# A change to a kernel

A Trainium2 kernel in raw Bass. Each change is traced through the code before it is run; then its result is given, and at the end why.

## The inputs

From the reference program:

~~~python
D_MODEL = 1024
BATCH = 1
SEQ = 256
DEPTH = 2
N_A_LAYERS = DEPTH // 2
N_B_LAYERS = DEPTH - N_A_LAYERS
A_HEADS = 4
A_QK_DIM = D_MODEL // 2 // A_HEADS
A_V_DIM = D_MODEL // A_HEADS
A_CHUNK = 64
GATE_SOFTCAP = 15.0
A_IN_DIM = 2 * A_HEADS * A_QK_DIM + 2 * A_HEADS * A_V_DIM + 2 * A_HEADS
B_GROUPS = ((128, 1), (512, 4), (2048, 16))
N_GROUPS = len(B_GROUPS)
B_HEAD_DIM = 64
B_HEADS = D_MODEL // B_HEAD_DIM
B_BLOCK = 128
REL_BUCKETS = 32
REL_MAX_DIST = 2048
D_FF = 2816
CONV_WIDTH = 3
EPS = 1e-6
kernel_name = "yoco_mlstm_dilated_attn_convffn"
_drawn_inputs = setup_inputs
def setup_inputs(seed: int = 0) -> dict:
    key = jax.random.key(seed)
    ks = jax.random.split(key, 20)
    f32 = jnp.float32
    nrm = lambda k, s, sc: jax.random.normal(k, s, f32) * sc
    att_w = N_GROUPS * B_HEADS * B_HEAD_DIM
    return {
        "x": nrm(ks[0], (BATCH, SEQ, D_MODEL), 1.0),
        "a_norm_g": 1.0 + nrm(ks[1], (N_A_LAYERS, D_MODEL), 0.02),
        "a_w_in": nrm(ks[2], (N_A_LAYERS, D_MODEL, A_IN_DIM), D_MODEL ** -0.5),
        "a_b_if": jnp.concatenate([nrm(ks[3], (N_A_LAYERS, A_HEADS), 0.1),
                                   3.0 + 3.0 * jax.random.uniform(ks[4], (N_A_LAYERS, A_HEADS), f32)], axis=-1),
        "a_hnorm_g": 1.0 + nrm(ks[5], (N_A_LAYERS, A_HEADS, A_V_DIM), 0.02),
        "a_w_out": nrm(ks[6], (N_A_LAYERS, A_HEADS * A_V_DIM, D_MODEL), (A_HEADS * A_V_DIM) ** -0.5),
        "kv_norm_g": 1.0 + nrm(ks[7], (D_MODEL,), 0.02),
        "w_kv": nrm(ks[8], (D_MODEL, 2 * att_w), D_MODEL ** -0.5),
        "b_norm_g": 1.0 + nrm(ks[9], (N_B_LAYERS, D_MODEL), 0.02),
        "b_w_q": nrm(ks[10], (N_B_LAYERS, D_MODEL, att_w), D_MODEL ** -0.5),
        "b_w_out": nrm(ks[11], (N_B_LAYERS, B_HEADS * B_HEAD_DIM, D_MODEL), (B_HEADS * B_HEAD_DIM) ** -0.5),
        "rel_bias": nrm(ks[12], (REL_BUCKETS, N_GROUPS * B_HEADS), 0.5),
        "f_norm_g": 1.0 + nrm(ks[13], (DEPTH, D_MODEL), 0.02),
        "f_w_up": nrm(ks[14], (DEPTH, D_MODEL, 2 * D_FF), D_MODEL ** -0.5),
        "f_conv_w": nrm(ks[15], (DEPTH, CONV_WIDTH, 2 * D_FF), CONV_WIDTH ** -0.5),
        "f_conv_b": nrm(ks[16], (DEPTH, 2 * D_FF), 0.01),
        "f_w_down": nrm(ks[17], (DEPTH, D_FF, D_MODEL), D_FF ** -0.5),
        "final_norm_g": 1.0 + nrm(ks[18], (D_MODEL,), 0.02),
    }
def setup_inputs(seed=0):
    import zlib
    import numpy as np
    out = dict(_drawn_inputs(seed))
    spreads = {}
    factors = {'a_hnorm_g': 4.619,
     'kv_norm_g': 8.0,
     'b_norm_g': 8.0,
     'f_norm_g': 2.861,
     'f_conv_b': 5.929,
     'final_norm_g': 2.901}
    for name, (base, spread) in spreads.items():
        noise = np.random.default_rng([zlib.crc32(name.encode()), seed]).standard_normal(out[name].shape)
        drawn = base * np.exp(spread * noise) if base else spread * noise
        out[name] = __import__('jax').numpy.asarray(drawn.astype(out[name].dtype))
    for name, factor in factors.items():
        out[name] = (out[name] * factor).astype(out[name].dtype)
    return out
~~~

## The kernel

This version passes the check below. Parts that the changes do not touch are left out, as marked.

~~~python
from contextlib import ExitStack
import concourse.bass as bass
import numpy as np
from concourse import mybir
P = 128
D = 1024
S = 256
KD = D // P
NT = S // P
CW = 256
SLOT = KD * CW
RING = 3
AH, DK, DV = 4, 128, 256
FF = 2816
KF = FF // P
PAIRS = FF // CW
NG, BH, DH = 3, 16, 64
HB = CW // DH
NHB = BH // HB
EPS = 1e-6
CAP = 15.0
BUCKETS, MAXD = 32, 2048
GROUPS = ((128, 1), (512, 4), (2048, 16))
DIST = 384
MASKED = -1e30
DOWN_K = ((0, 8), (8, 16), (16, 22))
U_IN, U_AOUT = 0, 12
U_UP0, U_DOWN0 = 16, 38
U_QKV, U_BOUT = 50, 86
U_UP1, U_DOWN1 = 90, 112
U_END = 124
T_IN, T_AOUT = 0, 12
T_UP0, T_DOWN0 = 16, 38
T_QKV, T_BOUT = 42, 78
T_UP1, T_DOWN1 = 82, 104
E_UP0, E_QKV, E_UP1, E_END = 24, 68, 140, 184
FB = (2, 3, 0, 1)
V_A, V_KV, V_B, V_F0, V_F1, V_FIN, V_HN = range(0, 56, 8)
V_CONV = 56
V_END = V_CONV + 2 * 4 * 2 * KF
BODY = (("q", 1), ("k", 1), ("q", 2), ("k", 2), ("v", 0), ("v", 1), ("v", 2), ("q", 0), ("k", 0))
U_BODY = 52
F32 = mybir.dt.float32
F32R = mybir.dt.float32r
ALU = mybir.AluOpType
ACT = mybir.ActivationFunctionType
def distance_tables():
    dist = 255 - np.arange(DIST)
    exact = BUCKETS // 2
    d = np.maximum(dist, 0)
    ratio = np.log(np.maximum(d, 1) / exact) / np.log(MAXD / exact)
    large = np.minimum(exact + (ratio * (BUCKETS - exact)).astype(np.int64), BUCKETS - 1)
    bucket = np.where(d < exact, d, large)
    onehot = (bucket[None, :] == np.arange(BUCKETS)[:, None]).astype(np.float32)
    mask = np.stack([np.where((dist >= 0) & (dist % dil == 0) & (dist <= win), 0.0, MASKED)
                     for win, dil in GROUPS]).astype(np.float32)
    group = np.repeat(np.eye(NG, dtype=np.float32), BH, axis=1)
    return onehot, mask, group
def build(nc, xT, vectors, b_if, a_w_in, a_w_out, w_kv, b_w_q, b_w_out, rel_bias, f_w_up,
          f_w_down, onehot, mask, group, out):
    ctx = ExitStack()
    with ctx:
        sems = {}
        def sem(name):
            sems[name] = ctx.enter_context(nc.semaphore(name))
            return sems[name]
        at = [(int(nc.sbuf_base) + 63) // 64 * 64]
        def place(name, shape, dt=F32, arena=None):
            cur = at if arena is None else arena
            n = 4
            for s in shape[1:]:
                n *= s
            t = nc.alloc_sbuf_tensor_at(name, shape, dt, offset=cur[0])
            cur[0] += (n + 63) // 64 * 64
            return t
        raw = [place(f"raw{s}", [P, SLOT]) for s in range(RING)]
        whi = [place(f"whi{s}", [P, KD, CW], F32R) for s in range(RING)]
        wlo = [place(f"wlo{s}", [P, KD, CW], F32R) for s in range(RING)]
        X = place("X", [P, KD, S])
        xsA = place("xsA", [P, KD, 2, S], F32R)
# ... lines 81 to 95 left out
        wg = place("wg", [P, KD, 2 * AH], F32, ar)
        wgh = place("wgh", [P, KD, 2 * AH], F32R, ar)
# ... lines 98 to 120 left out
        EE = place("EE", [P, AH, 384], F32, ar)
        SD = place("SD", [P, AH, 384], F32, ar)
        EB = place("EB", [P, AH, S], F32, ar)
# ... lines 124 to 135 left out
        QT = place("QT", [P, NG, 2, S], F32, ar)
        KT = place("KT", [P, NG, 2, S], F32, ar)
# ... lines 138 to 142 left out
        SB = place("SB", [P, 2, NG * S], F32, ar)
# ... lines 144 to 151 left out
        Y = place("Y", [P, KD, S], F32, ar)
        assert at[0] <= nc.sbuf_usable_end
        bank = [ctx.enter_context(nc.psum_tensor(f"bank{b}", [P, 512], F32)) for b in range(3)]
        two = [ctx.enter_context(nc.psum_tensor(f"banks{b}", [P, 1024], F32)) for b in (34, 56)]
        bank += [two[0][:, 0:512], two[0][:, 512:1024], two[1][:, 0:512], two[1][:, 512:1024]]
        bank.append(ctx.enter_context(nc.psum_tensor("bank7", [P, 512], F32)))
        bvd = nc.dram_tensor("bias_by_distance", (NG * BH, DIST), F32, kind="Internal")
        raw_in = [sem(f"raw_in{s}") for s in range(RING)]
        hi_done = [sem(f"hi_done{s}") for s in range(RING)]
        lo_done = [sem(f"lo_done{s}") for s in range(RING)]
        w_used = [sem(f"w_used{s}") for s in range(RING)]
        x_in = [sem("x_in0"), sem("x_in1")]
        v_in, c_in, g_in = sem("v_in"), sem("c_in"), sem("g_in")
        bv_out, bi_in, y_out = sem("bv_out"), [sem(f"bi_in{h}") for h in range(HB)], sem("y_out")
        consts = sem("consts")
        bt_done, bt_copied = sem("bt_done"), sem("bt_copied")
        tile_done = sem("tile_done")
        ev_done = sem("ev_done")
        x_new = sem("x_new")
        sq_done = sem("sq_done")
        acc_zero = sem("acc_zero")
        acc_done = sem("acc_done")
        xhi_done = sem("xhi_done")
        xlo_done = sem("xlo_done")
        warm = sem("warm")
        ss_done = sem("ss_done")
        root_done, rstd_done = sem("root_done"), sem("rstd_done")
        wgh_done, wgl_done, gtm_done = sem("wgh_done"), sem("wgl_done"), sem("gtm_done")
        gtt_done = sem("gtt_done")
        gates_ps, gseq, gact = sem("gates_ps"), sem("gseq"), sem("gact")
# ... lines 182 to 202 left out
        block = ctx.enter_context(nc.Block())
        def rnd(n, i=0, step=0):
            return n // RING + i * (step // RING) if step else n // RING
        def ge(eng, s, v):
            if not (isinstance(v, int) and v <= 0):
                eng.wait_ge(s, v)
        def col(c):
            return vcols[:, c:c + 1]
        def head_out(hb, h, part):
            rows = slice((h % 2) * DH, (h % 2 + 1) * DH)
            dst = aTs[rows, bass.ds(hb * 2 + h // 2, 1), part, :]\
                .rearrange("p a (b t) -> p (a b) t", b=NT)
            src = bank[(7, 4)[h // 2]][rows, (h % 2) * S:(h % 2 + 1) * S]\
                .rearrange("p (b t) -> p b t", b=NT)[:, :, ::-1]
            return dst, src
        def n_v(n):
            last, j = divmod(n - U_BODY, 27)
            return last * 18 + 2 * (j - 4)
        def conv_col(layer, tap, ch):
            return vcols[:, bass.ds(ch + (V_CONV + (4 * layer + tap) * 2 * KF), 1)]
        @block.sync
        def _(sp):
            def load(n, i, step, src, nk):
                s = n % RING
                if n >= RING:
                    sp.wait_ge(lo_done[s], rnd(n, i, step))
                sp.dma_start(raw[s][:, 0:nk * CW].rearrange("p (k c) -> p k c", c=CW),
                             src).then_inc(raw_in[s], 16)
            def cols(w, c):
                return w.rearrange("(k p) n -> p k n", p=P)[:, :, bass.ds(c, CW)]
            w_in = a_w_in[0]
            for u in range(12):
                load(U_IN + u, 0, 0, cols(w_in, u * CW), KD)
                if u == 0:
                    for half in range(2):
                        ks = slice(4 * half, 4 * half + 4)
                        sp.dma_start(X[:, ks, :], xT[:, ks, :]).then_inc(x_in[half], 16)
            for u in range(4):
                load(U_AOUT + u, 0, 0, cols(a_w_out[0], u * CW), KD)
            def ffn(layer, u_up, u_down):
                w = f_w_up[layer]
                def pair(n, i, step, p):
                    load(n, i, step, cols(w, p * CW), KD)
                    load(n + 1, i, step, cols(w, p * CW + FF), KD)
                pair(u_up, 0, 0, 0)
                with sp.Fori(0, 3) as i:
                    for j in range(3):
                        pair(u_up + 2 + 2 * j, i, 6, i * 3 + (1 + j))
                pair(u_up + 20, 0, 0, PAIRS - 1)
                wd = f_w_down[layer].rearrange("(k p) n -> p k n", p=P)
                with sp.Fori(0, 4) as i:
                    for j, (k0, k1) in enumerate(DOWN_K):
                        load(u_down + j, i, 3, wd[:, k0:k1, bass.ds(i * CW, CW)], k1 - k0)
            ffn(0, U_UP0, U_DOWN0)
            def block_unit(n, i, step, hb, kind, g):
                w = b_w_q[0] if kind == "q" else w_kv
                load(n, i, step, cols(w, hb * CW + (g + NG * (kind == "v")) * D), KD)
            block_unit(U_QKV, 0, 0, 0, "q", 0)
            block_unit(U_QKV + 1, 0, 0, 0, "k", 0)
# ... lines 262 to 269 left out
            for q in range(4):
                sp.wait_ge(yn_done, 2 * q + 2)
                sp.dma_start(out[:, 2 * q:2 * q + 2, :], Y[:, 2 * q:2 * q + 2, :])\
                    .then_inc(y_out, 16)
            sp.wait_ge(y_out, 16 * 4)
            sp.wait_ge(bv_out, 16)
        @block.gpsimd
        def _(pool):
            g = nc.gpsimd
            g.memset(ident[:], 0.0).then_inc(consts, 1)
            g.memset(sel[:], 0.0).then_inc(consts, 1)
            g.memset(ones[:], 1.0).then_inc(consts, 1)
            g.memset(epsc[:], EPS).then_inc(consts, 1)
            g.memset(onec[:], 1.0).then_inc(consts, 1)
            g.memset(gones[:], 1.0).then_inc(consts, 1)
            pool.wait_ge(consts, 6)
            g.affine_select(out=ident[:], in_=ident[:], compare_op=ALU.not_equal, fill=1.0, base=0,
                            pattern=[[-1, P]], channel_multiplier=1).then_inc(consts, 1)
            g.affine_select(out=sel[:], in_=sel[:], compare_op=ALU.not_equal, fill=1.0, base=0,
                            pattern=[[-1, AH], [0, P]], channel_multiplier=1).then_inc(consts, 1)
            def lo(n, i=0, step=0):
                s = n % RING
                pool.wait_ge(hi_done[s], rnd(n, i, step) + 1)
                g.tensor_tensor(wlo[s][:, :, :], raw[s][:, :].rearrange("p (k c) -> p k c", c=CW),
                                whi[s][:, :, :].bitcast(F32), ALU.subtract).then_inc(lo_done[s], 1)
            for n in range(U_IN, 6):
                if n % RING:
                    lo(n)
            pool.wait_ge(dm_exp, 2 * AH)
            g.affine_select(out=EE[:, :, 0:S], in_=EE[:, :, 0:S], compare_op=ALU.is_ge, fill=0.0,
                            base=0, pattern=[[0, AH], [1, S]], channel_multiplier=-1)\
                .then_inc(dm_done, 1)
            g.affine_select(out=EE[:, :, S:384], in_=EE[:, :, S:384], compare_op=ALU.is_ge,
                            fill=0.0, base=0, pattern=[[0, AH], [1, P]], channel_multiplier=-1)\
                .then_inc(dm_done, 1)
            with pool.Fori(0, (U_END - 7) // RING) as i:
                for n in (7, 8):
                    lo(n, i, RING)
        @block.scalar
        def _(act):
            a = nc.scalar
            def hi(n, i=0, step=0, k0=0, k1=KD):
                s = n % RING
                act.wait_ge(raw_in[s], (rnd(n, i, step) + 1) * 16)
                if n >= RING:
                    act.wait_ge(w_used[s], rnd(n, i, step))
                o = a.activation(whi[s][:, k0:k1, :], raw[s][:, k0 * CW:k1 * CW]
                                 .rearrange("p (k c) -> p k c", c=CW), ACT.Copy)
                if k1 == KD:
                    o.then_inc(hi_done[s], 1)
            def post(k, q, sets, i=0, dq=0):
                if q < KD:
                    act.wait_ge(x_in[k // 4], 16)
                else:
                    act.wait_ge(x_new, q + i * dq + (1 - KD))
                if q >= 2:
                    act.wait_ge(acc_done, q + i * dq - 1)
                for dst, gain in sets:
                    a.activation(dst[:, bass.ds(k, 1), 0, :], X[:, bass.ds(k, 1), :], ACT.Copy,
                                 scale=vcols[:, bass.ds(k + gain, 1)]).then_inc(xhi_done, 1)
                a.activation(sq[:, q % 2, :], X[:, bass.ds(k, 1), :].rearrange("p a t -> p (a t)"),
                             ACT.Square).then_inc(sq_done, 1)
            def warm_root():
                a.activation(wroot[:, :], epsc[:, :], ACT.Sqrt).then_inc(warm, 1)
            def root_of(s, width, b):
                act.wait_ge(ss_done, s + 1)
                if s:
                    act.wait_ge(rstd_done, s)
                a.activation(rstd[:, 0:width], bank[b][:, 0:width], ACT.Sqrt, bias=epsc[:, 0:1],
                             scale=1.0 / D).then_inc(root_done, 1)
            def gate(k):
                act.wait_ge(ev_done, 16 + k + 1)
                a.activation(sig[:, k, :], sig[:, k, :], ACT.Sigmoid).then_inc(sig_done, 1)
            def m_hi(k):
                act.wait_ge(hg_done, k + 1)
                a.activation(xsB[:, k, 0, :], hm[:, k // 2, k % 2, :], ACT.Copy)\
                    .then_inc(mhi_done, 1)
            act.dma_start(vcols[:, :], vectors).then_inc(v_in, 16)
            act.dma_start(wg[:, :, :], a_w_in[0].rearrange("(k p) n -> p k n", p=P)
                          [:, :, 12 * CW:12 * CW + 2 * AH]).then_inc(g_in, 16)
            act.dma_start(bif[:, :], b_if).then_inc(g_in, 16)
            act.dma_start(oh[:], onehot).then_inc(c_in, 16)
            act.dma_start(mk[:], mask).then_inc(c_in, 16)
            act.dma_start(gs[:], group).then_inc(c_in, 16)
            act.dma_start(rb[:], rel_bias).then_inc(c_in, 16)
            act.wait_ge(consts, 8)
            warm_root()
            hi(0)
            act.wait_ge(v_in, 16)
            for k in range(KD):
                post(k, k, ((xsA, V_A),))
            hi(1)
            root_of(0, S + NT, 7)
            hi(2)
            act.wait_ge(g_in, 32)
            a.activation(wgh[:, :, :], wg[:, :, :], ACT.Copy).then_inc(wgh_done, 1)
            for u in range(12):
                if u == 3:
                    act.wait_ge(gseq, 2)
                    a.activation(gt[:, :, :], gz[:, :, :], ACT.Tanh, scale=1.0 / CAP).then_inc(gact, 1)
                    act.wait_ge(gact, 1)
                    a.activation(gp[:, :], gt[:, 1, :], ACT.Exp, scale=-CAP).then_inc(gact, 1)
                    act.wait_ge(gact, 2)
                    a.activation(gl[:, :], gp[:, :], ACT.Ln, bias=onec[0:AH, 0:1])\
                        .then_inc(gact, 1)
                    act.wait_ge(bt_copied, 1)
                    act.dma_start(bvd.ap(), bv[:, :]).then_inc(bv_out, 16)
                    act.wait_ge(gseq, 6)
                    a.activation(gx[:, :], gd[:, :], ACT.Exp).then_inc(gates_done, 1)
                if u == 5:
                    for b in range(2):
                        act.wait_ge(eb_done, b + 1)
                        a.activation(EB[:, 2 * b:2 * b + 2, :],
                                     bank[(3, 7)[b]][:, :].rearrange("p (h t) -> p h t", h=2),
                                     ACT.Copy).then_inc(eb_copied, 1)
                    for e in range(2 * AH):
                        h, st = divmod(e, 2)
# ... lines 387 to 412 left out
            for u in range(4):
# ... lines 414 to 418 left out
                hi(U_AOUT + u + 3)
            def ffn(layer, u_up, e_up, u_down, q0, sets, s):
                f0, p0 = 4 * PAIRS * layer, PAIRS * layer
                def first_tap(p, g):
                    for c in range(2):
                        j = 2 * g + c
                        act.wait_ge(ev_done, 4 * p + (e_up + j + 1))
                        ge(act, mul_done if g else silu_done, p + p0)
                        ch = p * 2 + (KF * g + c)
                        a.activation(cb[:, j, :], ub[:, j, 2:S + 2], ACT.Identity,
                                     scale=conv_col(layer, 2, ch), bias=conv_col(layer, 3, ch))\
                            .then_inc(t1_done, 1)
                def h_hi(p):
                    act.wait_ge(mul_done, p + (p0 + 1))
                    a.activation(hs[:, bass.ds(p * 2, 2), 0, :], hb_[:, :, :], ACT.Copy)\
                        .then_inc(hhi_done, 1)
                def pair(n, p, i, step, first):
                    if first:
                        root_of(s, S, 6)
                    hi(n + 3, i, step)
                    first_tap(p, 0)
                    if not first:
                        h_hi(p - 1)
                    hi(n + 4, i, step)
                    first_tap(p, 1)
                    act.wait_ge(cB_done, 4 * p + (f0 + 2))
                    ge(act, mul_done, p + p0)
                    a.activation(gb[:, :, :], cb[:, 0:2, :], ACT.Silu).then_inc(silu_done, 1)
                pair(u_up, 0, 0, 0, True)
                with act.Fori(0, 3) as i:
                    for j in range(3):
                        pair(u_up + 2 + 2 * j, i * 3 + (1 + j), i, 6, False)
                pair(u_up + 20, PAIRS - 1, 0, 0, False)
                h_hi(PAIRS - 1)
                with act.Fori(0, 3) as i:
                    hi(u_down + 3, i, 3)
                    hi(u_down + 4, i, 3)
                    for c in range(2):
                        post(i * 2 + c, q0 + c, sets, i, 2)
                    hi(u_down + 5, i, 3)
                for n in (12, 13):
                    if u_down + n < U_END:
                        hi(u_down + n)
                warm_root()
                for k in (6, 7):
                    post(k, q0 + k, sets)
                if u_down + 14 < U_END:
                    hi(u_down + 14)
            ffn(0, U_UP0, E_UP0, U_DOWN0, 16, ((xsA, V_KV), (xsB, V_B)), 1)
            def block(i, step, last):
                n0 = U_BODY + (27 if last else 0)
                hb = NHB - 1 if last else i
                def load_bias(h):
                    src = bass.AP(bvd, (hb * HB + h) * DIST, [[1, P], [BH * DIST, NG], [1, S]])
                    act.dma_start(Bi[:, h % 2, :, :], src).then_inc(bi_in[h], 16)
                def soft(s):
                    h, tt = divmod(s, 2)
                    w = NG * P * (1 + tt)
                    act.wait_ge(nmx_done, hb * 8 + (s + 1))
                    a.activation(SB[:, s % 2, 0:w], SB[:, s % 2, 0:w], ACT.Exp,
                                 bias=nmx[:, s:s + 1], accum_out=lsum[:, s:s + 1])\
                        .then_inc(exp_done, 1)
                def v_hi(j, c):
                    if c:
                        act.wait_ge(w_used[(n0 + j) % RING], rnd(n0 + j, i, step) + 1)
                    else:
                        act.wait_ge(tile_done, hb * 9 + (T_QKV + 2 + j + 1))
                    a.activation(Vh[:, c, BODY[j][1], :], bank[(2 * (2 + j) + c) % 3][:, 0:S],
                                 ACT.Copy, scale=rstd[:, S + c:S + c + 1]).then_inc(vhi_done, 1)
                def p_hi(s):
                    h, tt = divmod(s, 2)
                    act.wait_ge(tr_done, hb * 8 + (s + 1))
                    a.activation(PTh[:, h, :, tt:2 * tt + 1, :],
                                 two[1][:, 0:NG * (1 + tt) * P]
                                 .rearrange("p (g b q) -> p g b q", g=NG, b=1 + tt), ACT.Copy)\
                        .then_inc(pthi_done, 1)
                def a_hi(h):
                    act.wait_ge(pv_done, hb * 2 + (h // 2 + 1))
                    a.activation(*head_out(hb, h, 0), ACT.Copy).then_inc(ahi_done, 1)
                act.wait_ge(bv_out, 16)
                load_bias(0)
# ... lines 500 to 529 left out
            for u in range(4):
                if u == 3:
                    warm_root()
                for c in range(2):
                    k = 2 * u + c
                    post(k, 24 + k, ((xsB, V_F1),))
                hi(U_BOUT + u + 3)
            ffn(1, U_UP1, E_UP1, U_DOWN1, 32, (), 3)
            root_of(4, S, 6)
        @block.vector
        def _(dve):
            v = nc.vector
            def lo(n, i=0, step=0, k0=0, k1=KD):
                if n % RING or n >= U_END:
                    return
                dve.wait_ge(hi_done[0], rnd(n, i, step) + 1)
                o = v.tensor_tensor(wlo[0][:, k0:k1, :],
                                    raw[0][:, k0 * CW:k1 * CW].rearrange("p (k c) -> p k c", c=CW),
                                    whi[0][:, k0:k1, :].bitcast(F32), ALU.subtract)
                if k1 == KD:
                    o.then_inc(lo_done[0], 1)
            def acc_clear(q):
                if q:
                    dve.wait_ge(ss_done, q // 8)
                v.memset(acc[:, :], 0.0).then_inc(acc_zero, 1)
                dve.wait_ge(acc_zero, q // 8 + 1)
            def post(k, q, x0, sets, i=0, dq=0):
                for m, (dst, gain) in enumerate(sets):
                    dve.wait_ge(xhi_done, x0 + m + 1 + i * (dq * len(sets)))
                    v.scalar_tensor_tensor(dst[:, bass.ds(k, 1), 1, :], X[:, bass.ds(k, 1), :],
                                           vcols[:, bass.ds(k + gain, 1)],
                                           dst[:, bass.ds(k, 1), 0, :].bitcast(F32),
                                           ALU.mult, ALU.subtract).then_inc(xlo_done, 1)
                dve.wait_ge(sq_done, q + i * dq + 1)
                ge(dve, acc_done, q + i * dq)
                v.tensor_tensor(acc[:, :], acc[:, :], sq[:, q % 2, :], ALU.add)\
                    .then_inc(acc_done, 1)
            def gated(k):
                dve.wait_ge(sig_done, k + 1)
                dve.wait_ge(hn_done, k // 2 + 1)
                hk = hm[:, k // 2, k % 2, :]
                v.scalar_tensor_tensor(hk, hk, col(V_HN + k), sig[:, k, :], ALU.mult, ALU.mult)\
                    .then_inc(hg_done, 1)
            def m_lo(k):
                dve.wait_ge(mhi_done, k + 1)
                v.tensor_tensor(xsB[:, k, 1, :], hm[:, k // 2, k % 2, :],
                                xsB[:, k, 0, :].bitcast(F32), ALU.subtract).then_inc(mlo_done, 1)
            def rstd_of(s, width):
                dve.wait_ge(root_done, s + 1)
                v.reciprocal(rstd[:, 0:width], rstd[:, 0:width]).then_inc(rstd_done, 1)
                dve.wait_ge(rstd_done, s + 1)
            def complete(c, m, n, i=0, step=0):
                if c:
                    dve.wait_ge(w_used[n % RING], rnd(n, i, step) + 1)
                else:
                    dve.wait_ge(tile_done, m + 1)
            def residual(k, c, m, n, b, i=0, step=0):
                complete(c, m, n, i, step)
                xk = X[:, bass.ds(k, 1), :].rearrange("p a t -> p (a t)")
                v.tensor_tensor(xk, xk, bank[b][:, 0:S], ALU.add).then_inc(x_new, 1)
            acc_clear(0)
            lo(0)
            dve.wait_ge(v_in, 16)
            for k in range(KD):
                dve.wait_ge(x_in[k // 4], 16)
                post(k, k, k, ((xsA, V_A),))
            rstd_of(0, S + NT)
            dve.wait_ge(wgh_done, 1)
            v.tensor_tensor(wgl[:, :, :], wg[:, :, :], wgh[:, :, :].bitcast(F32), ALU.subtract)\
                .then_inc(wgl_done, 1)
            for u in range(12):
                lo(u + 2)
                if u == 2:
                    dve.wait_ge(gates_ps, 1)
                    for tt in range(NT):
                        v.tensor_scalar(gtm[:, tt, :], bank[3][:, tt * 2 * AH:(tt + 1) * 2 * AH],
                                        rstd[:, S + tt:S + tt + 1], None, ALU.mult)\
                            .then_inc(gtm_done, 1)
                if u == 3:
# ... lines 609 to 611 left out
                    for j in range(2):
                        v.tensor_scalar(gz[:, j, :], bank[4][0:AH, j * S:(j + 1) * S],
                                        bif[:, j:j + 1], None, ALU.add).then_inc(gseq, 1)
                    dve.wait_ge(gact, 3)
                    v.tensor_tensor_scan(gn[:, :], gones[:, :], gl[:, :], 0.0, ALU.mult, ALU.add)\
# ... lines 617 to 623 left out
                    dve.wait_ge(gseq, 5)
                    v.tensor_tensor(gd[:, :], gn[:, :], gm[:, :], ALU.subtract).then_inc(gseq, 1)
                if u == 5:
                    dve.wait_ge(ct_done, 1)
                    v.tensor_copy(cS[:, :, :].rearrange("p s h -> p (s h)"),
                                  bank[4][:, 0:NT * AH]).then_inc(cs_done, 1)
                    dve.wait_ge(cs_done, 1)
                    for h in range(AH):
                        dve.wait_ge(mb_done, 2 * (h // 2) + 2)
                        m = bank[5 + h // 2][:, (h % 2) * S:(h % 2 + 1) * S]
                        v.tensor_scalar(EE[:, h, 0:S], m, cS[:, 0, h:h + 1], 0.0,
                                        ALU.subtract, ALU.max).then_inc(ee_done, 1)
                        v.tensor_scalar(EE[:, h, S:384], m[:, P:S], cS[:, 1, h:h + 1], 0.0,
                                        ALU.subtract, ALU.max).then_inc(ee_done, 1)
                if u == 6:
                    for h in range(AH):
# ... lines 640 to 686 left out
            for k in range(4, KD):
                m_lo(k)
            def outproj(u0, t0, q0, x0, sets):
                acc_clear(q0)
                for u in range(4):
                    lo(u0 + u + 2)
                    for c in range(2):
                        residual(2 * u + c, c, t0 + u, u0 + u, c)
                    for c in range(2):
                        dve.wait_ge(x_new, q0 + 2 * u + c + 1 - KD)
                        post(2 * u + c, q0 + 2 * u + c, x0 + 2 * u + c, sets)
            outproj(U_AOUT, T_AOUT, 8, 8, ((xsA, V_F0),))
            def ffn(layer, u_up, t_up, u_down, t_down, q0, x0, sets, s):
                f0, p0 = 4 * PAIRS * layer, PAIRS * layer
                def read_out(p, g, n, i, step):
                    for c in range(2):
                        j = 2 * g + c
                        complete(c, p * 2 + (t_up + g), n + g, i, step)
                        ge(dve, cB_done, 4 * p + (f0 - 4 + j + 1))
                        v.tensor_tensor(ub[:, j, 2:S + 2], bank[FB[j]][:, 0:S], rstd[:, 0:S], ALU.mult)\
                            .then_inc(ev_done, 1)
# ... lines 708 to 720 left out
                def product(p):
                    dve.wait_ge(silu_done, p + (p0 + 1))
                    dve.wait_ge(cB_done, 4 * p + (f0 + 4))
                    v.tensor_tensor(hb_[:, :, :], gb[:, :, :], cb[:, 2:4, :], ALU.mult)\
                        .then_inc(mul_done, 1)
                def h_lo(p):
                    dve.wait_ge(hhi_done, p + (p0 + 1))
                    v.tensor_tensor(hs[:, bass.ds(2 * p, 2), 1, :], hb_[:, :, :],
                                    hs[:, bass.ds(2 * p, 2), 0, :].bitcast(F32), ALU.subtract)\
                        .then_inc(hlo_done, 1)
# ... lines 731 to 754 left out
                def column(i, n, ii, step, last):
                    lo(n + 2, ii, step)
                    lo(n + 3, ii, step)
                    lo(n + 4, ii, step)
                    m = 6 if last else 0
                    for c in range(2):
                        residual(i * 2 + c, c, i + t_down, n + 2, 4 + c, ii, step)
                    for c in range(2):
                        dve.wait_ge(x_new, q0 + m + c + 1 - KD + ii * (0 if last else 2))
                        post(i * 2 + c, q0 + m + c, x0 + (m + c) * len(sets), sets, ii,
                             0 if last else 2)
# ... lines 766 to 773 left out
                def evac(j, c):
                    if j < 7 or not last:
                        read_qkv(n0 + j, i, step, hb * 9 + (2 + j), 2 + j, c, *BODY[j])
# ... lines 777 to 794 left out
                def normed(s):
                    w = NG * P * (1 + s % 2)
                    dve.wait_ge(exp_done, hb * 8 + (s + 1))
                    v.reciprocal(linv[:, s:s + 1], lsum[:, s:s + 1]).then_inc(linv_done, 1)
                    dve.wait_ge(linv_done, hb * 8 + (s + 1))
                    v.tensor_scalar(SB[:, s % 2, 0:w], SB[:, s % 2, 0:w], linv[:, s:s + 1], None,
                                    ALU.mult).then_inc(p_done, 1)
                def p_lo(s):
                    h, tt = divmod(s, 2)
                    dve.wait_ge(pthi_done, hb * 8 + (s + 1))
                    v.tensor_tensor(PTl[:, h, :, tt:2 * tt + 1, :],
                                    two[1][:, 0:NG * (1 + tt) * P]
                                    .rearrange("p (g b q) -> p g b q", g=NG, b=1 + tt),
                                    PTh[:, h, :, tt:2 * tt + 1, :].bitcast(F32), ALU.subtract)\
                        .then_inc(ptlo_done, 1)
                def a_lo(h):
                    dve.wait_ge(ahi_done, hb * HB + (h + 1))
                    dst, src = head_out(hb, h, 1)
                    v.tensor_tensor(dst, src, head_out(hb, h, 0)[0].bitcast(F32), ALU.subtract)\
                        .then_inc(alo_done, 1)
# ... lines 815 to 865 left out
                v.scalar_tensor_tensor(Y[:, k, :], X[:, k, :], col(V_FIN + k), rstd[:, 0:S],
                                       ALU.mult, ALU.mult).then_inc(yn_done, 1)
        @block.tensor
        def _(pe):
            t_ = nc.tensor
            def three(ps, hi_w, lo_w, hi_x, lo_x, first, last):
                t_.matmul(ps, hi_w, hi_x, start=first, stop=False)
                t_.matmul(ps, hi_w, lo_x, start=False, stop=False)
                return t_.matmul(ps, lo_w, hi_x, start=False, stop=last)
            def unit(n, xs, banks, i=0, step=0, ks=(0, KD), ktot=KD, wait_bank=(), k_wait=None, skip=0,
                     token_major=False):
                s = n % RING
                pe.wait_ge(lo_done[s], rnd(n, i, step) + 1)
                k0, k1 = ks
                order = [(k, c) for k in range(k0, k1) for c in range(2)] if k_wait else \
                    [(k, c) for c in range(2) for k in range(k0, k1)]
                order = [(k, c) for k, c in order if k >= skip]
                for k, c in order:
                    if k_wait and c == 0:
                        k_wait(k)
                    if k == k0 and c < len(wait_bank) and wait_bank[c] is not None:
                        ge(pe, *wait_bank[c])
                    cs = slice(c * P, (c + 1) * P)
                    first, last = k == 0, k == ktot - 1
                    kk = k - k0
                    if token_major:
                        ps = bank[banks[c]][:, 0:CW]
                        t_.matmul(ps, xs[:, k, 0, cs], whi[s][:, kk, :], start=first, stop=False)
                        t_.matmul(ps, xs[:, k, 0, cs], wlo[s][:, kk, :], start=False, stop=False)
                        mm = t_.matmul(ps, xs[:, k, 1, cs], whi[s][:, kk, :], start=False,
                                       stop=last)
                    else:
                        mm = three(bank[banks[c]][:, 0:S], whi[s][:, kk, cs], wlo[s][:, kk, cs],
                                   xs[:, k, 0, :], xs[:, k, 1, :], first, last)
                    if (k, c) == order[-1]:
                        mm.then_inc(w_used[s], 1)
                    elif last:
                        mm.then_inc(tile_done, 1)
            def sums(s, b, tokens):
                pe.wait_ge(acc_done, 8 * (s + 1))
                mm = t_.matmul(bank[b][:, 0:S], ones[:], acc[:, :], start=True, stop=True)
                if tokens:
                    for tt in range(NT):
                        mm = t_.matmul(bank[b][:, S + tt:S + tt + 1], acc[:, tt * P:(tt + 1) * P],
                                       ones[:, 0:1], start=True, stop=True)
                mm.then_inc(ss_done, 1)
            pe.wait_ge(consts, 8)
            for u in range(12):
                t = 2 * u
                waits = [(ev_done, t + c - 2) for c in range(2)]
                unit(U_IN + u, xsA, [t % 3, (t + 1) % 3], wait_bank=waits,
                     k_wait=(lambda k: pe.wait_ge(xlo_done, k + 1)) if u == 0 else None,
                     token_major=4 <= u < 8)
                if u == 0:
                    sums(0, 7, True)
                if u == 1:
                    pe.wait_ge(wgl_done, 1)
                    for tt in range(NT):
                        ps = bank[3][:, tt * 2 * AH:(tt + 1) * 2 * AH]
                        ts_ = slice(tt * P, (tt + 1) * P)
                        for k in range(KD):
                            t_.matmul(ps, xsA[:, k, 0, ts_], wgh[:, k, :], start=k == 0, stop=False)
                            t_.matmul(ps, xsA[:, k, 0, ts_], wgl[:, k, :], start=False, stop=False)
                            mm = t_.matmul(ps, xsA[:, k, 1, ts_], wgh[:, k, :], start=False,
                                           stop=k == KD - 1)
                    mm.then_inc(gates_ps, 1)
# ... lines 932 to 981 left out
                if u in (7, 9):
                    for h in (0, 1) if u == 7 else (2, 3):
# ... lines 984 to 987 left out
                        if h % 2:
                            mm.then_inc(hss_done, 1)
            def outproj(u0, e0, xs, k_wait, q0, skip=0):
                pe.wait_ge(ev_done, e0)
                for u in range(4):
                    unit(u0 + u, xs, [0, 1],
                         wait_bank=[(x_new, q0 - KD + 2 * u + c - 1) for c in range(2)] if u else (),
                         k_wait=None if u else k_wait, skip=0 if u else skip)
            def ffn(u_up, e_up, u_down, p0, xs, x0, q0, s):
                def pair(n, p, i, step, first):
                    for g in range(2):
                        if first:
                            waits = [(x_new, q0 - KD - 1 + c) for c in range(2)] if g else ()
                        else:
                            waits = [(ev_done, 4 * p + (e_up - 4 + 2 * g + c + 1)) for c in range(2)]
                        unit(n + g, xs, FB[2 * g:2 * g + 2], i, step, wait_bank=waits,
                             k_wait=(lambda k: pe.wait_ge(xlo_done, x0 + k + 1))
                             if first and not g else None)
                        if first and not g:
                            sums(s, 6, False)
                pair(u_up, 0, 0, 0, True)
                with pe.Fori(0, 3) as i:
                    for j in range(3):
                        pair(u_up + 2 + 2 * j, i * 3 + (1 + j), i, 6, False)
                pair(u_up + 20, PAIRS - 1, 0, 0, False)
                with pe.Fori(0, 4) as i:
                    for j, ks in enumerate(DOWN_K):
                        pe.wait_ge(hlo_done, p0 + ks[1] // 2)
                        unit(u_down + j, hs, [4, 5], i, 3, ks, KF,
                             wait_bank=[(x_new, i * 2 + (q0 - KD + c - 1)) for c in range(2)]
                             if j == 0 else ())
            outproj(U_AOUT, E_UP0, xsB, lambda k: pe.wait_ge(mlo_done, k + 1), 8)
            ffn(U_UP0, E_UP0, U_DOWN0, 0, xsA, 8, 16, 1)
            def tile_of(n, i, step, ev, u, c, kind, k_wait=None, midway=None):
                s = n % RING
                if c == 0:
                    pe.wait_ge(lo_done[s], rnd(n, i, step) + 1)
                pe.wait_ge(ev_done, ev + (c - 2))
                ps = bank[(2 * u + c) % 3][:, 0:CW]
                cs = slice(c * P, (c + 1) * P)
                xs = xsB if kind == "q" else xsA
                for k in range(KD):
                    if k_wait and c == 0:
                        k_wait(k)
                    if midway and k == KD // 2:
                        midway()
# ... lines 1034 to 1042 left out
            def block(i, step, last):
                n0 = U_BODY + (27 if last else 0)
                hb = NHB - 1 if last else i
                def tile(j, c, midway=None):
                    if j < 7 or not last:
                        tile_of(n0 + j, i, step, hb * 18 + (E_QKV + 2 * (2 + j)), 2 + j, c,
                                BODY[j][0], midway=midway)
                    elif midway:
                        midway()
# ... lines 1052 to 1064 left out
                def turned(s):
                    tt = s % 2
                    pe.wait_ge(p_done, hb * 8 + (s + 1))
                    if s:
                        pe.wait_ge(ptlo_done, hb * 8 + s)
                    for b in range(NG * (1 + tt)):
                        mm = t_.transpose(two[1][:, b * P:(b + 1) * P],
                                          SB[:, s % 2, b * P:(b + 1) * P], ident[:])
                    mm.then_inc(tr_done, 1)
                def mixed(c, midway=None):
                    pe.wait_ge(ptlo_done, hb * 8 + (4 * c + 4))
                    if c == 0:
# ... lines 1077 to 1089 left out
                    mm.then_inc(pv_done, 1)
                def projected(k0, k1, midway=None):
                    s = U_BOUT % RING
                    pe.wait_ge(lo_done[s], rnd(U_BOUT) + 1)
                    pe.wait_ge(alo_done, HB * (NHB - 1))
                    pe.wait_ge(ev_done, E_UP1)
                    for k in range(k0, k1):
                        if midway and k == k0 + 2:
                            midway()
                        for c in range(2):
                            cs = slice(c * P, (c + 1) * P)
                            three(bank[c][:, 0:S], whi[s][:, k, cs], wlo[s][:, k, cs],
                                  aTs[:, k, 0, :], aTs[:, k, 1, :], k == 0, False)
# ... lines 1103 to 1119 left out
            for u in range(2):
                for c in range(2):
                    tile_of(U_QKV + u, 0, 0, E_QKV + 2 * u, u, c, "qk"[u],
                            (lambda k: pe.wait_ge(xlo_done, 16 + 2 * k + 2)) if u == 0 else None)
                if u == 0:
                    sums(2, 7, True)
            with pe.Fori(0, NHB - 1) as i:
                block(i, 9, False)
            block(0, 0, True)
            outproj(U_BOUT, E_UP1, aTs, lambda k: pe.wait_ge(alo_done, 2 * k + 2), 24,
                    2 * (NHB - 1))
            ffn(U_UP1, E_UP1, U_DOWN1, PAIRS, xsB, 32, 32, 3)
            sums(4, 6, False)
def laid_out(inputs):
    def cols(a):
        return np.asarray(a).reshape(-1, P).T
    g = {n: np.asarray(a) for n, a in inputs.items()}
# ... lines 1137 to 1149 left out
def kernel(**inputs):
    import concourse.bacc as bacc
    from concourse.bass_utils import run_bass_kernel_spmd
    nc = bacc.Bacc("TRN2", target_bir_lowering=False, num_devices=1)
    arrays = laid_out(inputs)
    args = [nc.dram_tensor(f"in_{n}", a.shape, mybir.dt.from_np(a.dtype), kind="ExternalInput").ap()
            for n, a in arrays.items()]
    out = nc.dram_tensor("out", (P, KD, S), F32, kind="ExternalOutput").ap()
    build(nc, *args, out)
    r = run_bass_kernel_spmd(nc, [{f"in_{n}": a for n, a in arrays.items()}], core_ids=[0])
    return np.ascontiguousarray(r.results[0]["out"].transpose(2, 1, 0).reshape(1, S, D))
~~~

## The check

Each version is built for the chip and then run in the instruction-level simulator with its race detector on. The run must end, and the outputs must be finite and agree with the reference within bounds. A version can fail by a data race, a semaphore race, a deadlock, NaN or inf, wrong values, a read of memory that it has not written, or a refusal by the build. The simulator fills memory that was never written with NaN and refuses most reads of bytes that still belong to an earlier tile.

## Change 1, to the kernel above

~~~diff
--- before.py
+++ after.py
@@ -34,6 +34,7 @@
 T_QKV, T_BOUT = 42, 78
 T_UP1, T_DOWN1 = 82, 104
 E_UP0, E_QKV, E_UP1, E_END = 24, 68, 140, 184
+SHARE = 5
 FB = (2, 3, 0, 1)
 V_A, V_KV, V_B, V_F0, V_F1, V_FIN, V_HN = range(0, 56, 8)
 V_CONV = 56
@@ -161,6 +162,8 @@
         lo_done = [sem(f"lo_done{s}") for s in range(RING)]
         w_used = [sem(f"w_used{s}") for s in range(RING)]
         x_in = [sem("x_in0"), sem("x_in1")]
+        first_in, first_hi, first_lo = sem("first_in"), sem("first_hi"), sem("first_lo")
+        share_lo = sem("share_lo")
         v_in, c_in, g_in = sem("v_in"), sem("c_in"), sem("g_in")
         bv_out, bi_in, y_out = sem("bv_out"), [sem(f"bi_in{h}") for h in range(HB)], sem("y_out")
         consts = sem("consts")
@@ -231,12 +234,16 @@
             def cols(w, c):
                 return w.rearrange("(k p) n -> p k n", p=P)[:, :, bass.ds(c, CW)]
             w_in = a_w_in[0]
-            for u in range(12):
+            for half in range(2):
+                ks = slice(4 * half, 4 * half + 4)
+                sp.dma_start(X[:, ks, :], xT[:, ks, :]).then_inc(x_in[half], 16)
+            for half in range(2):
+                sp.dma_start(raw[0][:, half * SLOT // 2:(half + 1) * SLOT // 2]
+                             .rearrange("p (k c) -> p k c", c=CW),
+                             cols(w_in, 0)[:, 4 * half:4 * half + 4, :])\
+                    .then_inc(raw_in[0] if half else first_in, 16)
+            for u in range(1, 12):
                 load(U_IN + u, 0, 0, cols(w_in, u * CW), KD)
-                if u == 0:
-                    for half in range(2):
-                        ks = slice(4 * half, 4 * half + 4)
-                        sp.dma_start(X[:, ks, :], xT[:, ks, :]).then_inc(x_in[half], 16)
             for u in range(4):
                 load(U_AOUT + u, 0, 0, cols(a_w_out[0], u * CW), KD)
             def ffn(layer, u_up, u_down):
@@ -287,14 +294,16 @@
                             pattern=[[-1, P]], channel_multiplier=1).then_inc(consts, 1)
             g.affine_select(out=sel[:], in_=sel[:], compare_op=ALU.not_equal, fill=1.0, base=0,
                             pattern=[[-1, AH], [0, P]], channel_multiplier=1).then_inc(consts, 1)
-            def lo(n, i=0, step=0):
+            def lo(n, i=0, step=0, k0=0):
                 s = n % RING
                 pool.wait_ge(hi_done[s], rnd(n, i, step) + 1)
-                g.tensor_tensor(wlo[s][:, :, :], raw[s][:, :].rearrange("p (k c) -> p k c", c=CW),
-                                whi[s][:, :, :].bitcast(F32), ALU.subtract).then_inc(lo_done[s], 1)
+                g.tensor_tensor(wlo[s][:, k0:KD, :],
+                                raw[s][:, k0 * CW:SLOT].rearrange("p (k c) -> p k c", c=CW),
+                                whi[s][:, k0:KD, :].bitcast(F32), ALU.subtract)\
+                    .then_inc(lo_done[s], 1)
             for n in range(U_IN, 6):
                 if n % RING:
-                    lo(n)
+                    lo(n, k0=SHARE if n == 1 else 0)
             pool.wait_ge(dm_exp, 2 * AH)
             g.affine_select(out=EE[:, :, 0:S], in_=EE[:, :, 0:S], compare_op=ALU.is_ge, fill=0.0,
                             base=0, pattern=[[0, AH], [1, S]], channel_multiplier=-1)\
@@ -317,18 +326,19 @@
                                  .rearrange("p (k c) -> p k c", c=CW), ACT.Copy)
                 if k1 == KD:
                     o.then_inc(hi_done[s], 1)
-            def post(k, q, sets, i=0, dq=0):
-                if q < KD:
-                    act.wait_ge(x_in[k // 4], 16)
-                else:
-                    act.wait_ge(x_new, q + i * dq + (1 - KD))
-                if q >= 2:
-                    act.wait_ge(acc_done, q + i * dq - 1)
+            def gained(k, sets):
                 for dst, gain in sets:
                     a.activation(dst[:, bass.ds(k, 1), 0, :], X[:, bass.ds(k, 1), :], ACT.Copy,
                                  scale=vcols[:, bass.ds(k + gain, 1)]).then_inc(xhi_done, 1)
+            def squared(k, q, i=0, dq=0):
+                if q >= 2:
+                    act.wait_ge(acc_done, q + i * dq - 1)
                 a.activation(sq[:, q % 2, :], X[:, bass.ds(k, 1), :].rearrange("p a t -> p (a t)"),
                              ACT.Square).then_inc(sq_done, 1)
+            def post(k, q, sets, i=0, dq=0):
+                act.wait_ge(x_new, q + i * dq + (1 - KD))
+                gained(k, sets)
+                squared(k, q, i, dq)
             def warm_root():
                 a.activation(wroot[:, :], epsc[:, :], ACT.Sqrt).then_inc(warm, 1)
             def root_of(s, width, b):
@@ -345,24 +355,33 @@
                 a.activation(xsB[:, k, 0, :], hm[:, k // 2, k % 2, :], ACT.Copy)\
                     .then_inc(mhi_done, 1)
             act.dma_start(vcols[:, :], vectors).then_inc(v_in, 16)
+            act.wait_ge(consts, 8)
+            warm_root()
+            act.wait_ge(v_in, 16)
+            for k in range(KD):
+                if k % 4 == 0:
+                    act.wait_ge(x_in[k // 4], 16)
+                gained(k, ((xsA, V_A),))
+            act.wait_ge(first_in, 16)
+            a.activation(whi[0][:, 0:4, :], raw[0][:, 0:4 * CW]
+                         .rearrange("p (k c) -> p k c", c=CW), ACT.Copy).then_inc(first_hi, 1)
+            hi(0, k0=4)
+            for k in range(4):
+                squared(k, k)
             act.dma_start(wg[:, :, :], a_w_in[0].rearrange("(k p) n -> p k n", p=P)
                           [:, :, 12 * CW:12 * CW + 2 * AH]).then_inc(g_in, 16)
+            hi(1)
+            for k in range(4, KD):
+                squared(k, k)
             act.dma_start(bif[:, :], b_if).then_inc(g_in, 16)
+            hi(2)
+            root_of(0, S + NT, 7)
+            act.wait_ge(g_in, 32)
+            a.activation(wgh[:, :, :], wg[:, :, :], ACT.Copy).then_inc(wgh_done, 1)
             act.dma_start(oh[:], onehot).then_inc(c_in, 16)
             act.dma_start(mk[:], mask).then_inc(c_in, 16)
             act.dma_start(gs[:], group).then_inc(c_in, 16)
             act.dma_start(rb[:], rel_bias).then_inc(c_in, 16)
-            act.wait_ge(consts, 8)
-            warm_root()
-            hi(0)
-            act.wait_ge(v_in, 16)
-            for k in range(KD):
-                post(k, k, ((xsA, V_A),))
-            hi(1)
-            root_of(0, S + NT, 7)
-            hi(2)
-            act.wait_ge(g_in, 32)
-            a.activation(wgh[:, :, :], wg[:, :, :], ACT.Copy).then_inc(wgh_done, 1)
             for u in range(12):
                 if u == 3:
                     act.wait_ge(gseq, 2)
@@ -553,17 +572,21 @@
                     dve.wait_ge(ss_done, q // 8)
                 v.memset(acc[:, :], 0.0).then_inc(acc_zero, 1)
                 dve.wait_ge(acc_zero, q // 8 + 1)
-            def post(k, q, x0, sets, i=0, dq=0):
+            def gained(k, x0, sets, i=0, dq=0):
                 for m, (dst, gain) in enumerate(sets):
                     dve.wait_ge(xhi_done, x0 + m + 1 + i * (dq * len(sets)))
                     v.scalar_tensor_tensor(dst[:, bass.ds(k, 1), 1, :], X[:, bass.ds(k, 1), :],
                                            vcols[:, bass.ds(k + gain, 1)],
                                            dst[:, bass.ds(k, 1), 0, :].bitcast(F32),
                                            ALU.mult, ALU.subtract).then_inc(xlo_done, 1)
+            def added(q, i=0, dq=0):
                 dve.wait_ge(sq_done, q + i * dq + 1)
                 ge(dve, acc_done, q + i * dq)
                 v.tensor_tensor(acc[:, :], acc[:, :], sq[:, q % 2, :], ALU.add)\
                     .then_inc(acc_done, 1)
+            def post(k, q, x0, sets, i=0, dq=0):
+                gained(k, x0, sets, i, dq)
+                added(q, i, dq)
             def gated(k):
                 dve.wait_ge(sig_done, k + 1)
                 dve.wait_ge(hn_done, k // 2 + 1)
@@ -588,11 +611,24 @@
                 xk = X[:, bass.ds(k, 1), :].rearrange("p a t -> p (a t)")
                 v.tensor_tensor(xk, xk, bank[b][:, 0:S], ALU.add).then_inc(x_new, 1)
             acc_clear(0)
-            lo(0)
             dve.wait_ge(v_in, 16)
             for k in range(KD):
-                dve.wait_ge(x_in[k // 4], 16)
-                post(k, k, k, ((xsA, V_A),))
+                if k % 4 == 0:
+                    dve.wait_ge(x_in[k // 4], 16)
+                gained(k, k, ((xsA, V_A),))
+            dve.wait_ge(first_hi, 1)
+            v.tensor_tensor(wlo[0][:, 0:4, :], raw[0][:, 0:4 * CW]
+                            .rearrange("p (k c) -> p k c", c=CW),
+                            whi[0][:, 0:4, :].bitcast(F32), ALU.subtract).then_inc(first_lo, 1)
+            lo(0, k0=4)
+            for k in range(4):
+                added(k)
+            dve.wait_ge(hi_done[1], 1)
+            v.tensor_tensor(wlo[1][:, 0:SHARE, :], raw[1][:, 0:SHARE * CW]
+                            .rearrange("p (k c) -> p k c", c=CW),
+                            whi[1][:, 0:SHARE, :].bitcast(F32), ALU.subtract).then_inc(share_lo, 1)
+            for k in range(4, KD):
+                added(k)
             rstd_of(0, S + NT)
             dve.wait_ge(wgh_done, 1)
             v.tensor_tensor(wgl[:, :, :], wg[:, :, :], wgh[:, :, :].bitcast(F32), ALU.subtract)\
@@ -875,7 +911,8 @@
             def unit(n, xs, banks, i=0, step=0, ks=(0, KD), ktot=KD, wait_bank=(), k_wait=None, skip=0,
                      token_major=False):
                 s = n % RING
-                pe.wait_ge(lo_done[s], rnd(n, i, step) + 1)
+                if n:
+                    pe.wait_ge(lo_done[s], rnd(n, i, step) + 1)
                 k0, k1 = ks
                 order = [(k, c) for k in range(k0, k1) for c in range(2)] if k_wait else \
                     [(k, c) for c in range(2) for k in range(k0, k1)]
@@ -909,12 +946,20 @@
                         mm = t_.matmul(bank[b][:, S + tt:S + tt + 1], acc[:, tt * P:(tt + 1) * P],
                                        ones[:, 0:1], start=True, stop=True)
                 mm.then_inc(ss_done, 1)
+            def first_wait(k):
+                pe.wait_ge(xlo_done, k + 1)
+                if k == 0:
+                    pe.wait_ge(first_lo, 1)
+                elif k == 4:
+                    pe.wait_ge(lo_done[0], 1)
             pe.wait_ge(consts, 8)
             for u in range(12):
                 t = 2 * u
+                if u == 1:
+                    pe.wait_ge(share_lo, 1)
                 waits = [(ev_done, t + c - 2) for c in range(2)]
                 unit(U_IN + u, xsA, [t % 3, (t + 1) % 3], wait_bank=waits,
-                     k_wait=(lambda k: pe.wait_ge(xlo_done, k + 1)) if u == 0 else None,
+                     k_wait=None if u else first_wait,
                      token_major=4 <= u < 8)
                 if u == 0:
                     sums(0, 7, True)
~~~

### Trace

1. Hunks in diff order.
   - `SHARE = 5` is new, as are semaphores `first_in`, `first_hi`, `first_lo` and `share_lo`.
   - SP loads `X` first, then unit 0 in two halves into `raw[0]` (`first_in`, then `raw_in[0]`), then units 1 to 11.
   - Pool `lo` gains `k0`, and unit 1 starts at k=5.
   - ACT `post` is split into `gained` and `squared`, and the prologue is reordered.
   - DVE `post` is split into `gained` and `added`. Unit 0's low part is done in two halves, and DVE takes k 0..4 of unit 1's low part, incrementing `share_lo`.
   - PE skips the `lo_done` wait for n=0 and uses `first_wait`. It waits on `share_lo` before unit 1.

2. Unit 0 load. SLOT = 8*256 = 2048, so half 0 fills `raw[0]` columns 0..1023 and increments `first_in` by 16. Half 1 fills 1024..2047 and increments `raw_in[0]` by 16. Is the per-round count still right? Unit 0 gives `raw_in[0]` 16 and unit 3 gives 32, and `hi(3)` waits `(1 + 1) * 16` = 32. The two halves in flight have separate semaphores, so neither wait can be filled by the other DMA. The counts hold.

3. ACT, unit 0. The first activation follows `act.wait_ge(first_in, 16)` and reads k 0..3. `hi(0, k0=4)` waits `raw_in[0]` >= 16, writes k 4..7 and increments `hi_done[0]` to 1. Does DVE read `whi[0]` only after each write? Its first half waits `first_hi` 1, and `lo(0, k0=4)` waits `hi_done[0]` 1. Both halves of `wlo[0]` get written: k 0..3 with `first_lo`, k 4..7 with `lo_done[0]`.

4. PE, unit 0. With `k_wait` set, k is the outer loop. At k=0 `first_wait` waits `xlo_done` 1 and `first_lo` 1, and at k=4 it waits `lo_done[0]` 1. The condition `if n:` drops the entry wait only for n=0, and those two waits replace it. k 1..3 fall under `first_lo`, k 5..7 under `lo_done[0]`. No element of `wlo[0]` is read early.

5. Reuse of `raw[0]`. `load(3)` waits `lo_done[0]` >= 1. That increment comes from DVE's second half, which stands behind the first half in DVE's queue. The Trainium skill's PSUM page gives the VectorE queue as strict FIFO and says engine-attached updates fire on completion. `first_hi` and `hi_done[0]` cover the ACT reads. This slot is covered.

6. ACT and DVE handshakes: can they block each other?
   - ACT: `gained` 0..7, unit 0 halves, `squared` 0..3, `hi(1)`, `squared` 4..7.
   - DVE: `gained` 0..7, unit 0 halves, `added` 0..3, wait `hi_done[1]`, share, `added` 4..7.
   - `squared(2)` needs `acc_done` 1 and `squared(3)` needs 2. `added(0)` and `added(1)` need only `sq_done` 1 and 2.
   - `hi(1)` follows `squared(3)`, so DVE's wait on `hi_done[1]` is met.
   - `squared(4)` and `squared(5)` need `acc_done` 3 and 4, before the share. `squared(6)` needs 5, from `added(4)`, which has `sq_done` 5.
   - `squared(7)` needs 6, from `added(5)`.
   - Then `hi(2)` and `root_of` follow. `ss_done` needs `acc_done` 8 and PE unit 0, neither of which needs ACT's later work.

   The chain runs forward to its end.

7. The `sq` double buffer: `squared(q)` writes slot q%2 after `acc_done` >= q-1, so `added(q-2)` has finished. `gained` is outside that wait but touches only `xsA`, `X` and `vcols`, after `v_in` and `x_in`. DVE waits `xhi_done` k+1 before each `xsA` low write. Both are closed.

8. Later `post` calls on ACT use q >= 8, the first waiting `x_new` >= 1, so dropping the q < KD branch loses nothing. `c_in` DMAs now come after `wgh`. Their consumer is in omitted lines, so its position cannot be checked. The printed PE unit 0 and `sums(0, 7, True)` come before any use of ACT's later progress.

9. Unit 1, values and reads. Pool writes `wlo[1]` k 5..7 and increments `lo_done[1]` to 1. DVE writes k 0..4 and increments `share_lo` to 1. 5 + 3 = 8 covers KD. PE waits `share_lo` 1, then `unit(1)` waits `lo_done[1]` 1. `hi(4)` overwrites `whi[1]` after `w_used[1]` >= 1, which follows PE's unit 1 and so the share. `whi[1]` and `wlo[1]` are therefore closed. Input operands are fp32 SBUF on both engines, legal as before.

10. Unit 1, the staging buffer. DVE's share reads `raw[1][:, 0:SHARE * CW]`, columns 0..1279. Who may overwrite them? SP's `load(4)` has s = 1 and n >= RING, so it executes `sp.wait_ge(lo_done[s], rnd(n, i, step))` with `rnd(4)` = 1, and then the DMA writes all 2048 columns of `raw[1]`. Before the change that single increment meant that Pool had read the whole buffer. Now it means that Pool has read columns 1280..2047 only.

11. Does another path order the DVE read before that DMA? SP's earlier waits: `load(1)` and `load(2)` have none, and `load(3)` waits `lo_done[0]` >= 1, incremented by DVE's `lo(0, k0=4)`, which precedes the share in DVE's queue and says nothing about it. Pool's `lo(1)` waits `hi_done[1]` >= 1, from ACT after `squared(3)`. That reaches back to `added(1)` at most. `share_lo` is waited only by PE, and SP waits on nothing from PE before `load(4)`. So no chain leads from the share to the write of unit 4.

12. Timing might place the DVE read first: 1280 elements at about one per cycle against Pool's 768 at about 2.6 cycles, then DMA latency. But DVE has `added(2)` and `added(3)` possibly still ahead, and timing is not an ordering. The read and the write remain unordered on every schedule.

13. Later slots: `load(5)` waits `lo_done[2]` 1 from Pool's whole unit 2. Pool's unit 4 uses k0=0, and `load(7)` waits `lo_done[1]` 2. DVE shares only unit 1. The hole is confined to `raw[1]` between units 1 and 4.

14. Weighing: no deadlock, miscount or unwritten read appears. The one fault is the DMA write of unit 4 into `raw[1]` against DVE's read of columns 0..1279. A race detector that follows semaphores should report it early in the run, even if the values come out right. The forecast is a data race.

Verdict before the run: it fails with a data race (chance of passing: 5 in 100).

### Result

The version failed with a data race.

~~~text
RaceCondition: Single-core race (core 0)
WRITE(raw1_50) without proper synchronization with prior op READ(raw1_50) which is DVE instruction #16, but this WRITE is only synchronized with DVE instructions through #13. The current op is SDMA packets on HWDGE queue of SP (qSPDynamicHW) engines 0,1,2,3,4,5,6,7,8,9,10,11,12,13,14,15 (#7 on engine 0).
Prior Instruction I-1977 : DVE TensorTensor wait:S[hi_done1]>=1 out=[dt.float32r@wlo1_56_set:[[2048, 128], [1, 1280]]] in=[dt.float32@raw1_50_set:[[2048, 128], [1, 1280]], dt.float32@whi1_53_set:[[2048, 128], [1, 1280]]] op=AluOpType.subtract  update:S[share_lo]++1
Current Instruction I-137 :  SP DMACopy wait:S[lo_done1]>=1 out=[dt.float32@raw1_50_set:[[2048, 128], [256, 8], [1, 256]]] in=[dt.float32@in_a_w_in_set+1024:[[3080, 128], [394240, 8], [1, 256]]] queue=qSPDynamicHW mode=Copy oob_is_err=True cce_op=AluOpType.bypass single_packet=False ant_dge_precooked=True  update:S[raw_in1]+=16
~~~

## Trying a fix

Steps 10 and 11 already found this. I-1977 is the DVE share of 1280 columns, with update `share_lo`; I-137 is `load(4)` into `raw[1]`, waiting only `lo_done1` >= 1. SP must also wait for `share_lo` before unit 4, the only load that overwrites shared staging data.

~~~diff
--- before.py
+++ after.py
@@ -244,4 +244,6 @@
                     .then_inc(raw_in[0] if half else first_in, 16)
             for u in range(1, 12):
+                if u == 4:
+                    sp.wait_ge(share_lo, 1)
                 load(U_IN + u, 0, 0, cols(w_in, u * CW), KD)
             for u in range(4):
~~~

`share_lo` covers DVE's columns 0..1279 and `lo_done[1]` covers Pool's 1280..2047, so the unit 4 write follows both reads. The share needs `raw_in[1]` from `load(1)`, already issued, and nothing from unit 4, so the wait closes no cycle. `share_lo` rises only once, so its two waits need no further count. The remaining risk is a second fault in the reordered prologue or around the moved `c_in` loads, whose consumer is left out. Chance of passing: 93 in 100.

The patched version passed the check.

The pass confirms that the added order is enough in the simulator; the patched version was not run on a chip. The wait cures the fault and keeps the split of unit 1's low part. It gives up any overlap of unit 4's load, and of the SP loads queued behind it, with the share. A `share_lo` wait in Pool before unit 1's subtraction would also order them, but then the two parts of unit 1's subtraction could no longer run at the same time.

## Why change 1 failed

A buffer's release must cover every reader. The rule comes from the code, where Pool's whole-buffer read protected `raw[1]` before the change, and from the message. A chip could be harmed too: the Trainium skill's architecture overview states that engines synchronize only through semaphores. A late DVE read would subtract unit 1's high part from unit 4's weights and write that into `wlo[1]`.

The trace in hindsight. The forecast was right, and for the real cause. Steps 10 and 11 decided it. Step 11's "reaches back to `added(1)` at most" agrees with the message: `added(1)` is DVE instruction #13, counted from the memset of `acc`, and the share is #16.

Step 8 left the consumer of `c_in` open because it rests on left-out lines. The patched version keeps the `c_in` order, so its pass settles that doubt for the simulator, and it bears out step 6's finding of no deadlock.

To carry over. When part of a buffer's reading moves to another engine with its own semaphore, check that the next writer of that buffer is ordered after both readers, by a wait of its own or through a chain of waits. A wait by the consumer of the results helps only if the writer is ordered after that consumer: `hi(4)` is, through `w_used[1]`, and `load(4)` was not.
